# A change to a kernel

A Trainium2 kernel in raw Bass for eight cores. Each change is traced through the code before it is run; then its result is given, and at the end why.

## The inputs

From the reference program:

~~~python
D_MODEL = 1024
BATCH = 4
SEQ = 4096
DEPTH = 1
MIX_WIDTH = D_MODEL
CONV_WIDTH = MIX_WIDTH // 2
CONV_KERNEL = 31
GM_WIDTH = MIX_WIDTH - CONV_WIDTH
GM_HEADS = 8
GM_HEAD_DIM = GM_WIDTH // GM_HEADS
CHUNK = 128
IN_COLS = 2 * CONV_WIDTH + 2 * GM_WIDTH
MEM_LEN = 256
XA_HEADS = 4
XA_HEAD_DIM = D_MODEL // XA_HEADS
FFN_HIDDEN = ((8 * D_MODEL // 3 + 255) // 256) * 256
RMS_EPS = 1e-6
LN_EPS = 1e-5
def setup_inputs(seed: int = 0) -> dict:
    key = jax.random.key(seed)
    ks = jax.random.split(key, 24)
    f32 = jnp.float32
    def nrm(k, shape, scale):
        return jax.random.normal(k, shape, f32) * scale
    def gain(k, n):
        return jnp.ones((n,), f32) + 0.05 * jax.random.normal(k, (n,), f32)
    return {
        "x": nrm(ks[0], (BATCH, SEQ, D_MODEL), 1.0),
        "mem": nrm(ks[1], (BATCH, MEM_LEN, D_MODEL), 1.0),
        "norm_mix_g": gain(ks[2], D_MODEL),
        "w_in": nrm(ks[3], (D_MODEL, IN_COLS), D_MODEL ** -0.5),
        "b_in": nrm(ks[4], (IN_COLS,), 0.02),
        "conv_w": nrm(ks[5], (CONV_KERNEL, CONV_WIDTH), CONV_KERNEL ** -0.5),
        "conv_b": nrm(ks[6], (CONV_WIDTH,), 0.02),
        "conv_ln_g": gain(ks[7], CONV_WIDTH),
        "conv_ln_b": nrm(ks[8], (CONV_WIDTH,), 0.02),
        "gm_ln_g": gain(ks[9], GM_WIDTH),
        "gm_ln_b": nrm(ks[10], (GM_WIDTH,), 0.02),
        "gm_w_s": nrm(ks[11], (GM_HEADS, CHUNK, CHUNK), CHUNK ** -0.5),
        "gm_b_s": jnp.ones((GM_HEADS, CHUNK), f32) + 0.1 * jax.random.normal(ks[12], (GM_HEADS, CHUNK), f32),
        "w_out": nrm(ks[13], (MIX_WIDTH, D_MODEL), MIX_WIDTH ** -0.5),
        "norm_xa_g": gain(ks[14], D_MODEL),
        "mem_norm_g": gain(ks[15], D_MODEL),
        "xa_wq": nrm(ks[16], (D_MODEL, D_MODEL), D_MODEL ** -0.5),
        "xa_wkv": nrm(ks[17], (D_MODEL, 2 * D_MODEL), D_MODEL ** -0.5),
        "xa_wo": nrm(ks[18], (D_MODEL, D_MODEL), D_MODEL ** -0.5),
        "norm_ffn_g": gain(ks[19], D_MODEL),
        "ffn_w_gate_up": nrm(ks[20], (D_MODEL, 2 * FFN_HIDDEN), D_MODEL ** -0.5),
        "ffn_w_down": nrm(ks[21], (FFN_HIDDEN, D_MODEL), FFN_HIDDEN ** -0.5),
        "final_norm_g": gain(ks[22], D_MODEL),
    }
~~~

## The kernel

This version passes the check below. Parts that the changes do not touch are left out, as marked.

~~~python
import numpy as np
import concourse.bass as bass
import concourse.mybir as mybir
from concourse.bass_utils import run_bass_kernel_spmd
F32 = mybir.dt.float32
BF16 = mybir.dt.bfloat16
AF = mybir.ActivationFunctionType
ALU = mybir.AluOpType
NCORES = 8
D = 1024
TOK = 2048
NSUB = TOK // 128
MEM = 256
HID = 2816
FFN_GROUPS = [(0, 6), (6, 6), (12, 5), (17, 5)]
GMAX = 6
NT1 = TOK // 512
KCONV = 31
RMS_EPS = 1e-6
LN_EPS = 1e-5
SCALE = 256 ** -0.5
HEADS = 4
NT2 = TOK // 512
STEPS = [(gi, t) for gi in range(len(FFN_GROUPS)) for t in range(NT2)]
def following(i, r):
    if i + 1 == len(STEPS):
        return None
    if i + 2 == len(STEPS):
        return {1: 0, 2: 1, 4: 2, 5: 3, 6: 4}.get(r)
    return r if r < FFN_GROUPS[STEPS[i + 1][0]][1] else None
class Flag:
    def __init__(self, nc, name, tables):
        self.sem = nc.alloc_semaphore(name)
        self.n = 0
        self.known = tables.get(name, {})
        self.at = {}
        tables[name] = self.at
    def hit(self, *key):
        self.n += 1
        self.at[key] = self.n
        return 1
    def count(self, *key):
        return self.known.get(key, 1)
class Bank:
    def __init__(self, nc, i, half):
        self.half = half
        self.t = half[:, (i % 4) * 512:(i % 4 + 1) * 512]
        self.full = nc.alloc_semaphore("bank%d_full" % i)
        self.out = nc.alloc_semaphore("bank%d_out" % i)
        self.n = 0
    def f32(self, n=512):
        return self.t[:, 0:n]
    def b16(self):
        return self.t.bitcast(BF16)
class Ring:
    def __init__(self, banks):
        self.banks = banks
        self.i = 0
        self.where = {}
    def take(self, *key):
        b = self.banks[self.i % len(self.banks)]
        self.i += 1
        self.where[key] = (b, b.n)
        b.n += 1
        return self.where[key]
    def take4(self, *key):
        self.i = (self.i + 3) // 4 * 4
        return [self.take(*key, j) for j in range(4)]
    def find(self, *key):
        return self.where[key]
class Ctx:
    pass
def rows_landed(eng, k, n):
    eng.wait_ge(k.tr_hs[n % 4], 16 * (n // 4 + 1))
def early3(g):
    return {NSUB - 5: (0,), NSUB - 4: (1, 2), NSUB - 3: (3,)}.get(g, ())
def weights_landed(eng, k, g):
    eng.wait_ge(k.tr_P[g % 2], 16 * (g // 2 + 1))
KB = 1024
def declare(nc, tables):
    k = Ctx()
    def din(name, shape):
        return nc.dram_tensor(name, list(shape), F32, kind="ExternalInput").ap()
    k.x_d = din("x", [TOK, D])
    k.xh_d = din("xh", [32, D])
    k.mem_d = din("mem", [MEM, D])
    k.w_in_d = din("w_in", [D, 2048])
    k.w_out_d = din("w_out", [D, D])
    k.wqT_d = din("wqT", [D, D])
    k.wkv_d = din("xa_wkv", [D, 2 * D])
    k.wo_d = din("xa_wo", [D, D])
    k.wgu_d = din("ffn_w_gate_up", [D, 2 * HID])
    k.wd_d = din("ffn_w_down", [HID, D])
    k.g_mix_d = din("norm_mix_g", [D])
    k.g_xa_d = din("norm_xa_g", [D])
    k.g_ffn_d = din("norm_ffn_g", [D])
    k.g_fin_d = din("final_norm_g", [D])
    k.g_mem_d = din("mem_norm_g", [D])
    k.bv_d = din("bv", [512])
    k.vec_d = din("vec", [128, 40])
    k.tz_d = din("tz", [128, 4, 32, 2, 32])
    k.wst_d = din("wst", [128, 8, 128])
    k.mask_d = din("maskT", [128, 8, 128])
    k.bs_d = din("bs_rep", [128, 4, 128])
    k.ident_d = din("ident", [128, 128])
    k.out_d = nc.dram_tensor("out", [TOK, D], F32, kind="ExternalOutput").ap()
    def load(name):
        return nc.alloc_semaphore("ld_" + name)
    k.ld_ident, k.ld_vec, k.ld_gb1, k.ld_bs, k.ld_bv = (load(n) for n in ("ident", "vec", "gb1", "bs", "bv"))
    k.ld_x = [load("x%d" % g) for g in range(NSUB)]
    k.ld_xh, k.ld_wst, k.ld_mask = load("xh"), load("wst"), load("mask")
    k.ld_win = {n: load("win_" + n) for n in ("a0", "a1", "g0", "g1", "uv")}
    k.ld_tz = [load("tz%d" % i) for i in range(2)]
    k.ld_wout = load("wout")
    k.ld_wk, k.ld_wv, k.ld_wq, k.ld_wo = load("wk"), load("wv"), load("wq"), load("wo")
    k.ld_msb, k.ld_gbm, k.ld_gb2, k.ld_gb3, k.ld_gbf = (load(n) for n in ("msb", "gbm", "gb2", "gb3", "gbf"))
    k.ld_wg = [load("wg%d" % i) for i in range(4)]
    k.ld_wu = [load("wu%d" % i) for i in range(4)]
    k.ld_wd = [load("wd%d" % i) for i in range(4)]
    k.st_out = [nc.alloc_semaphore("st_out%d" % i) for i in range(4)]
    k.st_last = nc.alloc_semaphore("st_last")
    k.tr_hs = [nc.alloc_semaphore("tr_hs%d" % i) for i in range(4)]
    k.tr_P = [nc.alloc_semaphore("tr_P%d" % i) for i in range(2)]
    def flag(name):
        return Flag(nc, name, tables)
    k.ones, k.wsT, k.kc = flag("ones_made"), flag("wsT_made"), flag("kc_made")
    k.zero, k.tbd_p, k.tbd_v = flag("toeplitz_zeroed"), flag("toeplitz_by_pool"), flag("toeplitz_by_dve")
    k.stat, k.lnr, k.rstd = flag("sum_of_squares"), flag("log_mean_square"), flag("rstd_ready")
    k.hs = flag("scaled_rows")
    k.sigh, k.axh = flag("halo_sigmoid"), flag("halo_glu")
    k.aT = flag("glu_transposed")
    k.y, k.ysq = flag("conv_plus_bias"), flag("conv_squared")
    k.gv, k.bn, k.mv = flag("gelu_v"), flag("v_partial_moments"), flag("v_moments")
    k.lnv, k.rsv, k.vh = flag("v_log_variance"), flag("v_rstd"), flag("v_normal")
    k.lmean, k.lln, k.lrstd = flag("ln_mean"), flag("ln_log_variance"), flag("ln_rstd")
    k.sub, k.tt, k.app = flag("ln_centred"), flag("ln_scaled"), flag("ln_applied")
    k.mixg = flag("mix_gm")
    k.mx, k.ex, k.rc, k.pn = flag("row_maximum"), flag("exponentials"), flag("one_over_sum"), flag("attention_rows")
    k.yo = flag("output_rows")
    k.half = flag("half_mean_square")
    halves = [nc.alloc_psum_tensor("ps%s" % n, [128, 2048], F32) for n in "AB"]
    k.banks = [Bank(nc, i, halves[i // 4]) for i in range(8)]
    k.r1 = Ring(k.banks)
    k.r2 = Ring(k.banks)
    k.rs, k.ro, k.rb = Ring(k.banks[0:4]), Ring(k.banks[4:8]), Ring(k.banks[4:8])
    def tile(name, at, shape, dt):
        size = int(np.prod(shape[1:])) * (4 if dt == F32 else 2)
        assert at + size <= 229368 and at % 32 == 0, (name, at)
        return nc.alloc_sbuf_tensor_at("sb_" + name, list(shape), dt, offset=at)
    k.h = tile("h", 16512, [128, NSUB, D], F32)
    p = 16512 + 64 * KB
    k.identb = tile("identb", p, [128, 128], BF16)
    k.ones_b = tile("ones_b", p + 256, [128, 128], BF16)
    k.vec = tile("vec", p + 512, [128, 40], F32)
    k.stat_t = tile("stat", p + 672, [128, 4, NSUB], F32)
    k.lnr_t = tile("lnr", p + 928, [128, 4, NSUB], F32)
    k.rstd_t = tile("rstd", p + 1184, [128, 4, NSUB], F32)
    k.stath = tile("stath", p + 1440, [128, 12], F32)
    k.bn_t = [tile("bn%d" % i, p + 1504 + 96 * i, [128, 4, 6], F32) for i in range(2)]
    k.mv_t = [tile("mv%d" % i, p + 1696 + 32 * i, [128, 4, 2], F32) for i in range(2)]
    k.lnv_t = [tile("lnv%d" % i, p + 1760 + 32 * i, [128, 4], F32) for i in range(2)]
    k.rsv_t = [tile("rsv%d" % i, p + 1824 + 32 * i, [128, 4], F32) for i in range(2)]
    SM = p + 1888
    R0 = SM + 192
    R1, R2, R3, R4, R5 = R0 + 32 * KB, R0 + 48 * KB, R0 + 64 * KB, R0 + 72 * KB, R0 + 104 * KB
    R6 = R5 + 16 * KB + 256
    k.hnT1 = tile("hnT1", R0, [128, 8, TOK], BF16)
    k.w_uv = tile("w_uv", R1, [128, 8, D], BF16)
    k.w_glu = tile("w_glu", R2, [128, 8, D], BF16)
    k.tc = tile("tc", R3, [128, 2, 32, 2, 32], BF16)
    k.tbd = [tile("tbd%d" % i, R4 + 16 * KB * i, [128, 32, 2, 128], BF16) for i in range(2)]
    k.xhalo = tile("xhalo", R4 + 16 * KB, [128, D], F32)
    k.wst_f = tile("wst_f", R4 + 20 * KB, [128, 8, 128], F32)
    k.mask_f = tile("mask_f", R4 + 24 * KB, [128, 8, 128], F32)
    k.hsh = tile("hsh", R4 + 28 * KB, [128, D], BF16)
    k.aTT = tile("aTT", R5, [128, 4, 65, 32], BF16)
    k.yT = tile("yT", R5, [128, 4, 65 * 32], BF16)
    k.junk1 = tile("junk1", R6, [128, D], BF16)
    k.hs1 = [tile("hs1_%d" % i, R6 + 2 * KB + 2 * KB * i, [128, D], BF16) for i in range(2)]
    k.gb1 = tile("gb1", R6 + 6 * KB, [128, D], F32)
    k.sig_t = [tile("sig%d" % i, R6 + 10 * KB + KB * i, [128, 512], BF16) for i in range(2)]
    k.a_t = [tile("a%d" % i, R6 + 12 * KB + KB * i, [128, 512], BF16) for i in range(2)]
    k.hnTh = tile("hnTh", R6 + 14 * KB, [128, 8, 32], BF16)
    k.wsT_t = tile("wsT", R6 + 14 * KB + 512, [128, 8, 128], BF16)
    k.kc_t = tile("kc", R6 + 16 * KB + 512, [128, 4, 128], F32)
    k.bv = tile("bv", R6 + 18 * KB + 512, [128, 512], F32)
    k.sigh_t = tile("sigh", R6 + 20 * KB + 512, [128, 4, 32], BF16)
    k.ah_t = tile("ah", R6 + 20 * KB + 768, [128, 4, 32], BF16)
    k.ytmp = [tile("ytmp%d" % i, R6 + 10 * KB + 2 * KB * i, [128, 512], F32) for i in range(2)]
    k.gz = [tile("gz%d" % i, R6 + 6 * KB + 2 * KB * i, [128, 512], F32) for i in range(2)]
    k.gv_t = tile("gv", R3, [128, 8, 512], BF16)
    k.u_t = tile("u", R6 + 10 * KB, [128, 4, 512], BF16)
    k.tgm = [tile("tgm%d" % i, R6 + 2 * KB + 2 * KB * i, [128, 512], F32) for i in range(2)]
    k.w_out = tile("w_out", R4, [128, 8, D], BF16)
    k.gm_t = tile("gm", R4 + 16 * KB, [128, 4, TOK], BF16)
    k.ysq_t = [tile("ysq%d" % i, R2 + 4 * KB * i, [128, 4, 512], BF16) for i in range(2)]
    k.lnm = [tile("ln_mean%d" % i, R2 + 8 * KB + 2 * KB * i, [128, 512], F32) for i in range(2)]
    k.lns = [tile("ln_rstd%d" % i, R2 + 12 * KB + 2 * KB * i, [128, 512], F32) for i in range(2)]
    k.t1 = [tile("t1_%d" % i, R0 + 16 * KB + 4 * KB * i, [128, 512], F32) for i in range(4)]
    k.wk = tile("wk", R0, [128, 8, D], BF16)
    k.wv = tile("wv", R0 + 16 * KB, [128, 8, D], BF16)
    k.wqT = tile("wqT", R1, [128, 8, D], BF16)
    k.wo = tile("wo", R2, [128, 8, D], BF16)
    k.msb = tile("msb", R3, [128, 2, D], F32)
    k.KT = tile("KT", R4 + 44 * KB, [128, 8, MEM], BF16)
    k.VT = tile("VT", R0 + 68 * KB, [128, 8, MEM], BF16)
    k.A_t = tile("A", R0, [128, 8, D], BF16)
    k.B_t = tile("B", R0 + 16 * KB, [128, 8, D], BF16)
    k.gbm = tile("gbm", R6 + 10 * KB, [128, D], F32)
    k.mnT = tile("mnT", R6 + 10 * KB, [128, 8, MEM], BF16)
    k.hs2 = [tile("hs2_%d" % i, R6 + 10 * KB + 2 * KB * i, [128, D], BF16) for i in range(4)]
    k.junk2 = tile("junk2", R6, [128, D], BF16)
    k.gb2 = tile("gb2", R6 + 2 * KB, [128, D], F32)
    k.hnT2 = [tile("hnT2_%d" % i, R4 + 36 * KB + 2 * KB * i, [128, 8, 128], BF16) for i in range(4)]
    k.PT = [tile("PT%d" % i, R4 + 44 * KB + 2 * KB * i, [128, 8, 128], BF16) for i in range(2)]
    k.P = [tile("P%d" % i, R6 + 6 * KB + 2 * KB * i, [128, HEADS, MEM], BF16) for i in range(2)]
    k.nmax_t = [tile("nmax%d" % i, SM + 32 * i, [128, HEADS], F32) for i in range(2)]
    k.den_t = [tile("den%d" % i, SM + 64 + 32 * i, [128, HEADS], F32) for i in range(2)]
    k.rden_t = [tile("rden%d" % i, SM + 128 + 32 * i, [128, HEADS], F32) for i in range(2)]
    k.wg = [tile("wg0", R4, [128, 8, GMAX * 128], BF16), None]
    k.wu = [tile("wu0", R4 + 12 * KB, [128, 8, GMAX * 128], BF16), None]
    k.wd = [tile("wd0", R4 + 24 * KB, [128, GMAX, D], BF16), None]
    k.hnT3 = tile("hnT3", R0 + 36 * KB, [128, 8, TOK], BF16)
    k.wg[1] = tile("wg1", R0, [128, 8, GMAX * 128], BF16)
    k.wu[1] = tile("wu1", R0 + 12 * KB, [128, 8, GMAX * 128], BF16)
    k.wd[1] = tile("wd1", R0 + 24 * KB, [128, GMAX, D], BF16)
    k.gb3 = tile("gb3", R0 + 68 * KB, [128, D], F32)
    k.gbf = tile("gbf", R6 + 2 * KB, [128, D], F32)
    k.junk3 = k.junk2
    k.hs3 = k.hs2
    k.yb = [tile("yb%d" % j, R4 + 4 * KB * j, [128, D], F32) for j in range(4)]
    k.sgb = [tile("sg%d" % i, R6 + 6 * KB + 2 * KB * i, [128, 512], F32) for i in range(2)]
# ... lines 233 to 235 left out
    def rows(g):
        sp.dma_start(out=k.h[:, g, :], in_=k.x_d[g * 128:(g + 1) * 128, :]).then_inc(k.ld_x[g], 16)
# ... lines 238 to 263 left out
    def rows_transposed2(g):
        sp.wait_ge(k.hs.sem, k.hs.count(1, g))
        if g >= 4:
            for hf in range(2):
                b, n = k.rs.find("S", g - 4, hf)
                sp.wait_ge(b.full, n + 1)
        sp.dma_start_transpose(out=k.hnT2[g % 4][:], in_=k.hs2[(g + 2) % 4][:]).then_inc(k.tr_hs[g % 4], 16)
    def rows_transposed3(g):
        sp.wait_ge(k.hs.sem, k.hs.count(2, g))
        sp.dma_start_transpose(out=k.hnT3[:, :, g * 128:(g + 1) * 128],
                               in_=k.hs3[(g + 2) % 4][:]).then_inc(k.tr_hs[g % 4], 16)
    def weights_transposed(g):
        sp.wait_ge(k.pn.sem, k.pn.count(g))
        if g >= 2:
            for hf in range(2):
                b, n = k.ro.find("O", g - 2, hf)
                sp.wait_ge(b.full, n + 1)
        sp.dma_start_transpose(out=k.PT[g % 2][:],
                               in_=k.P[g % 2][:].rearrange("p h m -> p (h m)")).then_inc(k.tr_P[g % 2], 16)
# ... lines 283 to 311 left out
def load_group(pool, k, gi):
    c0, G = FFN_GROUPS[gi]
    bi = gi % 2
    wgu = k.wgu_d.rearrange("(k p) n -> p k n", p=128)
    pool.dma_start(out=k.wg[bi][:, :, 0:G * 128], in_=wgu[:, :, c0 * 128:(c0 + G) * 128]).then_inc(k.ld_wg[gi], 16)
    pool.dma_start(out=k.wu[bi][:, :, 0:G * 128],
                   in_=wgu[:, :, HID + c0 * 128:HID + (c0 + G) * 128]).then_inc(k.ld_wu[gi], 16)
    pool.dma_start(out=k.wd[bi][:, 0:G, :],
                   in_=k.wd_d[c0 * 128:(c0 + G) * 128, :].rearrange("(g p) n -> p g n", p=128)).then_inc(k.ld_wd[gi], 16)
def expand(eng, k, flag, ch):
    for q in range(4):
        if q > 0:
            eng.wait_ge(flag.sem, flag.count(ch, q - 1))
        i = eng.tensor_copy(out=k.tbd[ch % 2][32 * q:32 * q + 32, :, :, 32 * q:32 * q + 32],
                            in_=k.tc[32 * q:32 * q + 32, ch % 2, :, :, :])
        i.then_inc(flag.sem, flag.hit(ch, q))
def pool_program(pool, k):
    w_in_v = k.w_in_d.rearrange("(k p) n -> p k n", p=128)
# ... lines 330 to 356 left out
    def conv_squares(t):
        pool.wait_ge(k.y.sem, k.y.count(3, t))
        if t >= 2:
            b, n = k.r1.find("Eq", t - 2)
            pool.wait_ge(b.full, n + 1)
        for c in range(4):
            src = k.yT[:, c, 32 + 512 * t:32 + 512 * (t + 1)]
            i = pool.tensor_tensor(out=k.ysq_t[t % 2][:, c, :], in0=src, in1=src, op=ALU.mult)
            i.then_inc(k.ysq.sem, k.ysq.hit(t, c))
    def mixed(t):
        for c in range(4):
            b, n = k.r1.find("mix", t, c)
            pool.wait_ge(b.out, n + 1)
            b, n = k.r1.find("u", t, c)
            pool.wait_ge(b.out, n + 1)
            i = pool.tensor_tensor(out=k.gm_t[:, c, 512 * t:512 * (t + 1)], in0=k.tgm[c % 2][:], in1=k.u_t[:, c, :],
                                   op=ALU.mult)
            i.then_inc(k.mixg.sem, k.mixg.hit(t, c))
    conv_squares(0)
# ... lines 376 to 404 left out
def pe_program(pe, k):
    def group(b, n, out, pairs):
        if n:
            pe.wait_ge(b.out, n)
        m = len(pairs)
        for j, (l, r) in enumerate(pairs):
            i = pe.matmul(out, lhsT=l, rhs=r, start=(j == 0), stop=(j == m - 1))
        i.then_inc(b.full, 1)
    def transposes(ring, key, src):
        b, n = ring.take(*key)
        if n:
            pe.wait_ge(b.out, n)
        pv = b.b16()
        for c in range(len(src)):
            i = pe.transpose(out=pv[:, c * 128:(c + 1) * 128], in_=src[c], identity=k.identb[:])
        i.then_inc(b.full, 1)
    def made(ring, *key):
        b, n = ring.find(*key)
        pe.wait_ge(b.out, n + 1)
    def rows(hs):
        return [hs[:, c * 128:(c + 1) * 128] for c in range(8)]
    def A1(t, s):
        g = 4 * t + s
        pe.wait_ge(k.hs.sem, k.hs.count(0, g))
        transposes(k.r1, ("A1", g), rows(k.hs1[g % 2]))
    def hn1(q, t):
        return k.hnT1[:, q, 512 * t:512 * (t + 1)]
    def glu_gate(t, c):
        pe.wait_ge(k.ld_win["g%d" % (c // 2)], 16)
        b, n = k.r1.take("glu", t, "g", c)
        group(b, n, b.f32(), [(k.w_glu[:, q, 512 + c * 128:512 + (c + 1) * 128], hn1(q, t)) for q in range(8)])
    def glu_value(t, c):
        pe.wait_ge(k.ld_win["a%d" % (c // 2)], 16)
        b, n = k.r1.take("glu", t, "a", c)
        group(b, n, b.f32(), [(k.w_glu[:, q, c * 128:(c + 1) * 128], hn1(q, t)) for q in range(8)])
    def halo():
        made(k.r1, "halo")
        for nm, c0 in (("g", 512), ("a", 0)):
            b, n = k.r1.take("haloglu", nm)
            if n:
                pe.wait_ge(b.out, n)
            for c in range(4):
                for q in range(8):
                    i = pe.matmul(b.t[:, c * 32:(c + 1) * 32], lhsT=k.w_glu[:, q, c0 + c * 128:c0 + (c + 1) * 128],
                                  rhs=k.hnTh[:, q, :], start=(q == 0), stop=(q == 7))
            i.then_inc(b.full, 1)
# ... lines 451 to 511 left out
    def v(t):
        for s in range(4):
            b, n = k.r1.take("v", t, s)
            at = 512 * t + 128 * s
            group(b, n, b.f32(), [(k.hnT1[:, q, at:at + 128], k.w_uv[:, q, 512:1024]) for q in range(8)])
    def u(t):
        for c in range(4):
            b, n = k.r1.take("u", t, c)
            group(b, n, b.f32(), [(k.w_uv[:, q, c * 128:(c + 1) * 128], hn1(q, t)) for q in range(8)])
    def mix(t):
# ... lines 522 to 525 left out
        for s in range(4):
            b, n = four[s]
            pe.wait_ge(k.vh.sem, k.vh.count(t, s))
            for hd in range(8):
                i = pe.matmul(b.t[(hd % 2) * 64:(hd % 2 + 1) * 64, (hd // 2) * 128:(hd // 2 + 1) * 128],
                              lhsT=k.gv_t[:, 4 * (t % 2) + s, hd * 64:(hd + 1) * 64], rhs=k.wsT_t[:, hd, :],
                              start=True, stop=True)
            i.then_inc(b.full, 1)
    def conv_sums(t):
        pe.wait_ge(k.y.sem, k.y.count(3, t))
        b, n = k.r1.take("Es", t)
        group(b, n, b.f32(), [(k.ones_b[:], k.yT[:, c, 32 + 512 * t:32 + 512 * (t + 1)]) for c in range(4)])
        pe.wait_ge(k.ysq.sem, k.ysq.count(t, 3))
        b, n = k.r1.take("Eq", t)
        group(b, n, b.f32(), [(k.ones_b[:], k.ysq_t[t % 2][:, c, :]) for c in range(4)])
    def project(t, s):
        pe.wait_ge(k.app.sem, k.app.count(t, 3))
        pe.wait_ge(k.mixg.sem, k.mixg.count(t, 3))
        pe.wait_ge(k.ld_wout, 16)
        at = 512 * t + 128 * s
        for hf in range(2):
            b, n = k.r1.take("W", t, s, hf)
            group(b, n, b.f32(), [(k.yT[:, q, 32 + at:32 + at + 128] if q < 4 else k.gm_t[:, q - 4, at:at + 128],
                                   k.w_out[:, q, hf * 512:(hf + 1) * 512]) for q in range(8)])
# ... lines 550 to 589 left out
    def memory(nm, w):
        for j in range(4):
            b, n = k.r2.take(nm, j)
            if n:
                pe.wait_ge(b.out, n)
            for dc in (2 * j, 2 * j + 1):
                for q in range(8):
                    i = pe.matmul(b.t[:, (dc % 2) * MEM:(dc % 2 + 1) * MEM], lhsT=w[:, q, dc * 128:(dc + 1) * 128],
                                  rhs=k.mnT[:, q, :], start=(q == 0), stop=(q == 7))
            i.then_inc(b.full, 1)
    def gate_up(i, c):
        gi, t = STEPS[i]
        bi = gi % 2
        for nm, w in (("G", k.wg[bi]), ("U", k.wu[bi])):
            b, n = k.r2.take(nm, i, c)
            group(b, n, b.f32(), [(w[:, q, c * 128:(c + 1) * 128], k.hnT3[:, q, t * 512:(t + 1) * 512])
                                  for q in range(8)])
# ... lines 607 to 623 left out
    def scores(g):
        rows_landed(pe, k, g)
        for hf in range(2):
            b, n = k.rs.take("S", g, hf)
            group(b, n, b.f32(), [(k.hnT2[g % 4][:, q, :], k.A_t[:, q, hf * 512:(hf + 1) * 512]) for q in range(8)])
    def output(g):
        weights_landed(pe, k, g)
        for hf in range(2):
            b, n = k.ro.take("O", g, hf)
            group(b, n, b.f32(), [(k.PT[g % 2][:, j, :], k.B_t[:, j, hf * 512:(hf + 1) * 512]) for j in range(8)])
# ... lines 634 to 665 left out
    for i, (gi, t) in enumerate(STEPS):
        G = FFN_GROUPS[gi][1]
# ... lines 668 to 686 left out
def act_program(act, k):
    def bias(i):
        return k.vec[:, i:i + 1]
    def full(ring, *key):
        b, n = ring.find(*key)
        act.wait_ge(b.full, n + 1)
        return b
    def out(ring, *key):
        b, n = ring.find(*key)
        act.wait_ge(b.out, n + 1)
    def squares(si, g, junk):
        act.wait_ge(k.stat.sem, k.stat.n)
        i = act.activation(out=junk[:], in_=k.h[:, g, :], func=AF.Square, accum_out=k.stat_t[:, si, g:g + 1])
        i.then_inc(k.stat.sem, k.stat.hit(si, g))
    def finish(si, lo, hi):
        act.wait_ge(k.stat.sem, k.stat.count(si, hi - 1))
        i = act.activation(out=k.lnr_t[:, si, lo:hi], in_=k.stat_t[:, si, lo:hi], func=AF.Ln, scale=1.0 / D, bias=RMS_EPS)
        i.then_inc(k.lnr.sem, k.lnr.hit(si, hi))
        act.wait_ge(k.lnr.sem, k.lnr.count(si, hi))
        i = act.activation(out=k.rstd_t[:, si, lo:hi], in_=k.lnr_t[:, si, lo:hi], func=AF.Exp, scale=-0.5)
        i.then_inc(k.rstd.sem, k.rstd.hit(si, hi))
    def finish_h(lo, n, key, np_=128):
        act.wait_ge(k.stat.sem, k.stat.count(key))
        i = act.activation(out=k.stath[0:np_, 4 + lo:4 + lo + n], in_=k.stath[0:np_, lo:lo + n], func=AF.Ln, scale=1.0 / D,
                           bias=RMS_EPS)
        i.then_inc(k.lnr.sem, k.lnr.hit(key))
        act.wait_ge(k.lnr.sem, k.lnr.count(key))
        i = act.activation(out=k.stath[0:np_, 8 + lo:8 + lo + n], in_=k.stath[0:np_, 4 + lo:4 + lo + n], func=AF.Exp, scale=-0.5)
        i.then_inc(k.rstd.sem, k.rstd.hit(key))
    def stats1(t):
        if t == 0:
            half_stats1(0)
            half_stats1(2)
        else:
            for s in range(4):
                act.wait_ge(k.ld_x[4 * t + s], 16)
                squares(0, 4 * t + s, k.junk1)
            finish(0, 4 * t, 4 * t + 4)
    def half_stats1(g):
        for s in range(2):
            act.wait_ge(k.ld_x[g + s], 16)
            squares(0, g + s, k.junk1)
        finish(0, g, g + 2)
    def sigmoid(t, c):
        if c >= 2:
            out(k.r1, "glu", t, "a", c - 2)
        elif t > 0:
            out(k.r1, "glu", t - 1, "a", c + 2)
        b = full(k.r1, "glu", t, "g", c)
        i = act.activation(out=k.sig_t[c % 2][:], in_=b.f32(), func=AF.Sigmoid, bias=bias(4 + c))
        i.then_inc(b.out, 1)
    stats1(0)
    act.wait_ge(k.ld_vec, 16)
    sigmoid(0, 0)
    sigmoid(0, 1)
    half_stats1(4)
    sigmoid(0, 2)
    half_stats1(6)
    sigmoid(0, 3)
    stats1(2)
    act.wait_ge(k.ld_xh, 16)
    act.wait_ge(k.stat.sem, k.stat.n)
    i = act.activation(out=k.junk1[0:32, :], in_=k.xhalo[0:32, :], func=AF.Square, accum_out=k.stath[0:32, 0:1])
    i.then_inc(k.stat.sem, k.stat.hit("halo"))
    finish_h(0, 1, "halo", 32)
    for t in range(1, NT1):
        for c in range(4):
            sigmoid(t, c)
            if t == 2 and c == 0:
                b = full(k.r1, "haloglu", "g")
                for j in range(4):
                    i = act.activation(out=k.sigh_t[:, j, :], in_=b.t[:, j * 32:(j + 1) * 32], func=AF.Sigmoid,
                                       bias=bias(4 + j))
                    if j < 3:
                        i.then_inc(k.sigh.sem, k.sigh.hit(j))
                    else:
                        i.then_inc(b.out, 1)
            if t + 2 < NT1:
                act.wait_ge(k.ld_x[4 * t + 8 + c], 16)
                squares(0, 4 * t + 8 + c, k.junk1)
        if t + 2 < NT1:
            finish(0, 4 * t + 8, 4 * t + 12)
    for ch in range(4):
        for t in range(NT1):
            out(k.r1, "C", ch, t)
            i = act.activation(out=k.yT[:, ch, 32 + 512 * t:32 + 512 * (t + 1)], in_=k.ytmp[(4 * ch + t) % 2][:],
                               func=AF.Identity, bias=bias(16 + ch))
            i.then_inc(k.y.sem, k.y.hit(ch, t))
    def gelu_v(t):
        for s in range(4):
            out(k.r1, "v", t, s)
            if t >= 2:
                full(k.r1, "mix", t - 2, s)
            elif t == 0 and s == 0:
                act.wait_ge(k.tbd_v.sem, k.tbd_v.count(3, 3))
            i = act.activation(out=k.gv_t[:, 4 * (t % 2) + s, :], in_=k.gz[s % 2][:], func=AF.Gelu_apprx_tanh)
            i.then_inc(k.gv.sem, k.gv.hit(t, s))
    def gelu_u(t):
        for c in range(4):
            b = full(k.r1, "u", t, c)
            if t > 0:
                act.wait_ge(k.mixg.sem, k.mixg.count(t - 1, c))
            elif c == 0:
                act.wait_ge(k.y.sem, k.y.count(3, 3))
            i = act.activation(out=k.u_t[:, c, :], in_=b.f32(), func=AF.Gelu_apprx_tanh, bias=bias(8 + c))
            i.then_inc(b.out, 1)
    def rstd_v(t):
        act.wait_ge(k.mv.sem, k.mv.count(t, 3))
        if t >= 2:
            act.wait_ge(k.vh.sem, k.vh.count(t - 2, 3))
        i = act.activation(out=k.lnv_t[t % 2][:], in_=k.mv_t[t % 2][:, :, 1], func=AF.Ln, bias=LN_EPS)
        i.then_inc(k.lnv.sem, k.lnv.hit(t))
        act.wait_ge(k.lnv.sem, k.lnv.count(t))
        i = act.activation(out=k.rsv_t[t % 2][:], in_=k.lnv_t[t % 2][:], func=AF.Exp, scale=-0.5)
        i.then_inc(k.rsv.sem, k.rsv.hit(t))
    def ln_moments(t):
        b = full(k.r1, "Es", t)
        if t >= 2:
            act.wait_ge(k.tt.sem, k.tt.count(t - 2, 3))
        else:
            full(k.r1, "glu", NT1 - 1, "a", 3)
        i = act.activation(out=k.lnm[t % 2][:], in_=b.f32(), func=AF.Copy, scale=1.0 / 512)
        i.then_inc(k.lmean.sem, k.lmean.hit(t))
        i = act.activation(out=k.lns[t % 2][:], in_=b.f32(), func=AF.Square, scale=1.0 / 512)
        i.then_inc(b.out, 1)
    def ln_rstd(t):
        out(k.r1, "Eq", t)
        i = act.activation(out=k.lns[t % 2][:], in_=k.lns[t % 2][:], func=AF.Ln, bias=LN_EPS)
        i.then_inc(k.lln.sem, k.lln.hit(t))
        act.wait_ge(k.lln.sem, k.lln.count(t))
        i = act.activation(out=k.lns[t % 2][:], in_=k.lns[t % 2][:], func=AF.Exp, scale=-0.5)
        i.then_inc(k.lrstd.sem, k.lrstd.hit(t))
    def ln_apply(t):
        for c in range(4):
            act.wait_ge(k.tt.sem, k.tt.count(t, c))
            i = act.activation(out=k.yT[:, c, 32 + 512 * t:32 + 512 * (t + 1)], in_=k.t1[c][:], func=AF.Silu,
                               scale=bias(20 + c), bias=bias(24 + c))
            i.then_inc(k.app.sem, k.app.hit(t, c))
    def squares_mix(t, lo=0, hi=4):
        for s in range(lo, hi):
            out(k.r1, "W", t, s, 0)
            out(k.r1, "W", t, s, 1)
            squares(1, 4 * t + s, k.junk1)
    gelu_v(0)
    rstd_v(0)
    gelu_u(0)
    gelu_v(1)
    rstd_v(1)
    gelu_u(1)
    ln_moments(0)
    gelu_v(2)
    rstd_v(2)
    ln_rstd(0)
    gelu_u(2)
    ln_moments(1)
    gelu_v(3)
    ln_apply(0)
    rstd_v(3)
    ln_rstd(1)
    gelu_u(3)
    ln_apply(1)
    squares_mix(0)
    ln_moments(2)
    ln_rstd(2)
    finish(1, 0, 4)
    ln_apply(2)
    squares_mix(1, 0, 3)
    ln_moments(3)
    squares_mix(1, 3)
    ln_rstd(3)
    finish(1, 4, 8)
    ln_apply(3)
    act.wait_ge(k.ld_msb, 16)
    for mc in range(2):
        act.wait_ge(k.stat.sem, k.stat.n)
        i = act.activation(out=k.junk1[:], in_=k.msb[:, mc, :], func=AF.Square, accum_out=k.stath[:, 2 + mc:3 + mc])
        i.then_inc(k.stat.sem, k.stat.hit("mem" if mc else "mem0"))
    finish_h(2, 2, "mem")
    squares_mix(2)
    finish(1, 8, 12)
    squares_mix(3, 0, 2)
    for mc in range(2):
        b = full(k.r1, "mem", mc)
        i = act.activation(out=k.mnT[:, :, mc * 128:(mc + 1) * 128], in_=b.b16().rearrange("p (c t) -> p c t", c=8),
                           func=AF.Copy)
        i.then_inc(b.out, 1)
    squares_mix(3, 2)
    finish(1, 12, 16)
    for j in range(4):
        b = full(k.r2, "KT", j)
        i = act.activation(out=k.KT[:, 2 * j:2 * j + 2, :], in_=b.f32().rearrange("p (c m) -> p c m", c=2), func=AF.Copy)
        i.then_inc(b.out, 1)
    for q in range(8):
        b = full(k.r2, "A", q, 0)
        act.activation(out=k.A_t[:, q, 0:512], in_=b.f32(), func=AF.Copy, scale=SCALE).then_inc(b.out, 1)
    def exponentials(g):
        for hd in range(HEADS):
            b, n = k.rs.find("S", g, hd // 2)
            act.wait_ge(k.mx.sem, k.mx.count(g, hd // 2))
            if g >= 2 and hd == 0:
                act.wait_ge(k.pn.sem, k.pn.count(g - 2))
                weights_landed(act, k, g - 2)
            i = act.activation(out=k.P[g % 2][:, hd, :], in_=b.t[:, (hd % 2) * MEM:(hd % 2 + 1) * MEM], func=AF.Exp,
                               bias=k.nmax_t[g % 2][:, hd:hd + 1], accum_out=k.den_t[g % 2][:, hd:hd + 1])
            if hd % 2 == 0:
                i.then_inc(k.ex.sem, k.ex.hit(g, hd))
            else:
                i.then_inc(b.out, 1)
    def squares_out(g):
        out(k.ro, "O", g, 0)
        out(k.ro, "O", g, 1)
        squares(2, g, k.junk2)
        if g % 4 == 3:
            finish(2, g - 3, g + 1)
    exponentials(0)
    for j in range(8):
        b = full(k.rb, "B", j, 0)
        act.activation(out=k.B_t[:, j, 0:512], in_=b.f32(), func=AF.Copy).then_inc(b.out, 1)
    exponentials(1)
    for g in range(NSUB):
        if g + 2 < NSUB:
            exponentials(g + 2)
        squares_out(g)
    order = [(i, c) for i in range(len(STEPS)) for c in range(FFN_GROUPS[STEPS[i][0]][1])]
    def gate(i, c):
        m = order.index((i, c))
        b = full(k.r2, "G", i, c)
        if m >= 2:
            out(k.r2, "U", *order[m - 2])
        act.activation(out=k.sgb[m % 2][:], in_=b.f32(), func=AF.Silu).then_inc(b.out, 1)
    def last_stats(g):
        i, s = len(STEPS) - NT2 + g // 4, g % 4
        out(k.r2, "DN", i, s, 0)
        out(k.r2, "DN", i, s, 1)
        squares(3, g, k.junk3)
    def last_row_stats():
        g = NSUB - 1
        out(k.r2, "DN", len(STEPS) - 1, 3, 0)
        act.wait_ge(k.stat.sem, k.stat.n)
        i = act.activation(out=k.junk3[:, 0:512], in_=k.h[:, g, 0:512], func=AF.Square, accum_out=k.stath[:, 0:1])
        i.then_inc(k.stat.sem, k.stat.hit("first_half"))
        act.wait_ge(k.stat.sem, k.stat.count("first_half"))
        i = act.activation(out=k.stath[:, 1:2], in_=k.stath[:, 0:1], func=AF.Copy, scale=1.0 / D, bias=RMS_EPS)
        i.then_inc(k.half.sem, k.half.hit())
        out(k.r2, "DN", len(STEPS) - 1, 3, 1)
        i = act.activation(out=k.junk3[:, 512:1024], in_=k.h[:, g, 512:1024], func=AF.Square,
                           accum_out=k.stat_t[:, 3, g:g + 1])
        i.then_inc(k.stat.sem, k.stat.hit(3, g))
        act.wait_ge(k.half.sem, k.half.count())
        act.wait_ge(k.stat.sem, k.stat.count(3, g))
        i = act.activation(out=k.lnr_t[:, 3, g:g + 1], in_=k.stat_t[:, 3, g:g + 1], func=AF.Ln, scale=1.0 / D,
                           bias=k.stath[:, 1:2])
        i.then_inc(k.lnr.sem, k.lnr.hit(3, g + 1))
        act.wait_ge(k.lnr.sem, k.lnr.count(3, g + 1))
        i = act.activation(out=k.rstd_t[:, 3, g:g + 1], in_=k.lnr_t[:, 3, g:g + 1], func=AF.Exp, scale=-0.5)
        i.then_inc(k.rstd.sem, k.rstd.hit(3, g + 1))
    for c in range(6):
# ... lines 944 to 960 left out
def dve_program(dve, k):
    def bias(i):
        return k.vec[:, i:i + 1]
    def full(ring, *key):
        b, n = ring.find(*key)
        dve.wait_ge(b.full, n + 1)
        return b
    def out(ring, *key):
        b, n = ring.find(*key)
        dve.wait_ge(b.out, n + 1)
    dve.wait_ge(k.ld_gb1, 16)
    def scaled1(g):
        dve.wait_ge(k.rstd.sem, k.rstd.count(0, g // 2 * 2 + 2 if g < 8 else g // 4 * 4 + 4))
        if g >= 2:
            full(k.r1, "A1", g - 2)
        i = dve.scalar_tensor_tensor(out=k.hs1[g % 2][:], in0=k.h[:, g, :], scalar=k.rstd_t[:, 0, g:g + 1],
                                     in1=k.gb1[:], op0=ALU.mult, op1=ALU.mult)
        i.then_inc(k.hs.sem, k.hs.hit(0, g))
    def transposed1(g):
        b = full(k.r1, "A1", g)
        i = dve.tensor_copy(out=k.hnT1[:, :, g * 128:(g + 1) * 128].bitcast(F32),
                            in_=b.f32().rearrange("p (c t) -> p c t", c=8))
        i.then_inc(b.out, 1)
    def glu(t, c):
# ... lines 985 to 988 left out
        elif t > 0:
            dve.wait_ge(k.aT.sem, k.aT.count(t - 1, c + 2))
        i = dve.scalar_tensor_tensor(out=k.a_t[c % 2][:], in0=b.f32(), scalar=bias(c), in1=k.sig_t[c % 2][:],
                                     op0=ALU.add, op1=ALU.mult)
        i.then_inc(b.out, 1)
        out(k.r1, "glu", t, "a", c)
# ... lines 995 to 997 left out
    def halo_rows():
        dve.wait_ge(k.rstd.sem, k.rstd.count("halo"))
        i = dve.scalar_tensor_tensor(out=k.hsh[0:32, :], in0=k.xhalo[0:32, :], scalar=k.stath[0:32, 8:9],
                                     in1=k.gb1[0:32, :], op0=ALU.mult, op1=ALU.mult)
        i.then_inc(k.hs.sem, k.hs.hit("halo"))
    def halo_transposed():
        b = full(k.r1, "halo")
        i = dve.tensor_copy(out=k.hnTh[:].rearrange("p c t -> p (c t)").bitcast(F32), in_=b.f32(128))
        i.then_inc(b.out, 1)
    def halo_glu():
# ... lines 1008 to 1010 left out
        for c in range(4):
            i = dve.scalar_tensor_tensor(out=k.ah_t[:, c, :], in0=b.t[:, c * 32:(c + 1) * 32], scalar=bias(c),
                                         in1=k.sigh_t[:, c, :], op0=ALU.add, op1=ALU.mult)
            if c < 3:
                i.then_inc(k.axh.sem, k.axh.hit(c))
# ... lines 1016 to 1018 left out
        dve.wait_ge(k.axh.sem, k.axh.count(2))
        i = dve.tensor_scalar(out=k.ah_t[:], in0=k.ah_t[:], scalar1=k.vec[:, 36:37], scalar2=None, op0=ALU.mult)
        i.then_inc(k.axh.sem, k.axh.hit("masked"))
        dve.wait_ge(k.axh.sem, k.axh.count("masked"))
# ... lines 1023 to 1045 left out
    for t in range(1, NT1):
        nxt = 4 * t + 4
        more = t + 1 < NT1
        for c in range(4):
# ... lines 1050 to 1055 left out
                transposed1(nxt + 2)
                transposed1(nxt + 3)
            if t == 1 and c == 2:
                halo_rows()
            glu(t, c)
            if c == 0 and more:
                scaled1(nxt + 1)
                transposed1(nxt)
            if c == 1 and more:
                scaled1(nxt + 2)
            if t == 1 and c == 0:
                dve.wait_ge(k.ld_wst, 16)
                dve.wait_ge(k.ld_mask, 16)
                i = dve.tensor_tensor(out=k.wsT_t[:], in0=k.wst_f[:], in1=k.mask_f[:], op=ALU.mult)
                i.then_inc(k.wsT.sem, k.wsT.hit())
            if t == 1 and c == 3:
                halo_transposed()
            if t == 2 and c == 0:
                halo_glu()
            if t == 2 and c == 2:
                dve.wait_ge(k.ld_bs, 16)
                b = full(k.r1, "rowsum")
                for j in range(4):
                    i = dve.scalar_tensor_tensor(out=k.kc_t[:, j, :], in0=b.t[:, j * 128:(j + 1) * 128],
                                                 scalar=bias(32 + j), in1=k.kc_t[:, j, :], op0=ALU.mult, op1=ALU.add)
                    if j < 3:
                        i.then_inc(k.kc.sem, k.kc.hit(j))
                    else:
                        i.then_inc(b.out, 1)
    dve.wait_ge(k.aT.sem, k.aT.count(NT1 - 1, 3))
    for ch in range(4):
        for t in range(NT1):
            if t == 0:
                for j in range(4):
                    b = full(k.r1, "C", ch, j)
            m = 4 * ch + t
            if m >= 2:
                dve.wait_ge(k.y.sem, k.y.count((m - 2) // 4, (m - 2) % 4))
            b, n = k.r1.find("C", ch, t)
            i = dve.transpose(out=k.ytmp[m % 2][:].rearrange("p (b t) -> p b t", t=32),
                              in_=b.half[:].rearrange("p (r b) -> p b r", b=64)[:, 16 * t:16 * t + 16, :])
            i.then_inc(b.out, 1)
        if ch < 2:
            if ch == 0:
                dve.wait_ge(k.ld_tz[1], 16)
            expand(dve, k, k.tbd_v, ch + 2)
    def v_rows(t):
        for s in range(4):
            b = full(k.r1, "v", t, s)
            if s >= 2:
                dve.wait_ge(k.gv.sem, k.gv.count(t, s - 2))
            elif t > 0:
                dve.wait_ge(k.gv.sem, k.gv.count(t - 1, s + 2))
            i = dve.tensor_tensor(out=k.gz[s % 2][:], in0=b.f32(), in1=k.bv[:], op=ALU.add)
            i.then_inc(b.out, 1)
            if s > 0:
                v_moments(t, s - 1)
        v_moments(t, 3)
    def v_moments(t, s):
        dve.wait_ge(k.gv.sem, k.gv.count(t, s))
        if t >= 2 and s == 0:
            dve.wait_ge(k.vh.sem, k.vh.count(t - 2, 3))
            dve.wait_ge(k.mv.sem, k.mv.count(t - 2, 3))
        i = dve.bn_stats(out=k.bn_t[t % 2][:, s, :], in_=k.gv_t[:, 4 * (t % 2) + s, :])
        i.then_inc(k.bn.sem, k.bn.hit(t, s))
        dve.wait_ge(k.bn.sem, k.bn.count(t, s))
        i = dve.bn_aggr(out=k.mv_t[t % 2][:, s, :], in_=k.bn_t[t % 2][:, s, :])
        i.then_inc(k.mv.sem, k.mv.hit(t, s))
    def v_normal(t):
        dve.wait_ge(k.rsv.sem, k.rsv.count(t))
        for s in range(4):
            gv = k.gv_t[:, 4 * (t % 2) + s, :]
            i = dve.tensor_scalar(out=gv, in0=gv, scalar1=k.mv_t[t % 2][:, s, 0:1], scalar2=k.rsv_t[t % 2][:, s:s + 1],
                                  op0=ALU.subtract, op1=ALU.mult)
            i.then_inc(k.vh.sem, k.vh.hit(t, s))
    def mixed(t):
        for j in range(4):
            full(k.r1, "mix", t, j)
        for c in range(4):
            b, n = k.r1.find("mix", t, c)
            if c >= 2:
                dve.wait_ge(k.mixg.sem, k.mixg.count(t, c - 2))
            elif t > 0:
                dve.wait_ge(k.mixg.sem, k.mixg.count(t - 1, c + 2))
            i = dve.scalar_tensor_tensor(out=k.tgm[c % 2][:].rearrange("p (s t) -> p s t", s=4),
                                         in0=b.half[:].rearrange("p (s c t) -> p c s t", s=4, c=4)[:, c],
                                         scalar=bias(28 + c),
                                         in1=k.kc_t[:, c, :].unsqueeze(1).broadcast_to([128, 4, 128]),
                                         op0=ALU.mult, op1=ALU.add)
            i.then_inc(b.out, 1)
    def variance(t):
        b = full(k.r1, "Eq", t)
        out(k.r1, "Es", t)
        i = dve.scalar_tensor_tensor(out=k.lns[t % 2][:], in0=b.f32(), scalar=1.0 / 512, in1=k.lns[t % 2][:],
                                     op0=ALU.mult, op1=ALU.subtract)
        i.then_inc(b.out, 1)
    def ln_scale(t):
        dve.wait_ge(k.lmean.sem, k.lmean.count(t))
        if t == 0:
            full(k.r1, "u", 1, 3)
        for c in range(4):
            if t > 0:
                dve.wait_ge(k.app.sem, k.app.count(t - 1, c))
            i = dve.tensor_tensor(out=k.t1[c][:], in0=k.yT[:, c, 32 + 512 * t:32 + 512 * (t + 1)],
                                  in1=k.lnm[t % 2][:], op=ALU.subtract)
            i.then_inc(k.sub.sem, k.sub.hit(t, c))
            if c == 0:
                dve.wait_ge(k.lrstd.sem, k.lrstd.count(t))
            dve.wait_ge(k.sub.sem, k.sub.count(t, c))
            i = dve.tensor_tensor(out=k.t1[c][:], in0=k.t1[c][:], in1=k.lns[t % 2][:], op=ALU.mult)
            i.then_inc(k.tt.sem, k.tt.hit(t, c))
    def accumulate(ring, key, g, hf):
        b = full(ring, *key)
        i = dve.tensor_tensor(out=k.h[:, g, hf * 512:(hf + 1) * 512], in0=b.f32(), in1=k.h[:, g, hf * 512:(hf + 1) * 512],
                              op=ALU.add)
        i.then_inc(b.out, 1)
    def projected(t):
        for s in range(4):
            for hf in range(2):
                accumulate(k.r1, ("W", t, s, hf), 4 * t + s, hf)
    def scaled2(g):
        dve.wait_ge(k.rstd.sem, k.rstd.count(1, g // 4 * 4 + 4))
        if g >= 4:
            rows_landed(dve, k, g - 4)
        elif g < 2:
            full(k.r1, "mem", g)
        else:
            full(k.r2, "VT", 3)
        i = dve.scalar_tensor_tensor(out=k.hs2[(g + 2) % 4][:], in0=k.h[:, g, :], scalar=k.rstd_t[:, 1, g:g + 1],
                                     in1=k.gb2[:], op0=ALU.mult, op1=ALU.mult)
        i.then_inc(k.hs.sem, k.hs.hit(1, g))
    dve.wait_ge(k.ld_bv, 16)
    v_rows(0)
    v_normal(0)
    v_rows(1)
    mixed(0)
    v_normal(1)
    variance(0)
    v_rows(2)
    mixed(1)
    v_normal(2)
    variance(1)
    v_rows(3)
    ln_scale(0)
    mixed(2)
    v_normal(3)
    ln_scale(1)
    projected(0)
    mixed(3)
    variance(2)
    ln_scale(2)
    projected(1)
    variance(3)
    ln_scale(3)
    projected(2)
    dve.wait_ge(k.ld_gbm, 16)
    dve.wait_ge(k.rstd.sem, k.rstd.count("mem"))
    dve.wait_ge(k.mixg.sem, k.mixg.count(NT1 - 1, 3))
    for mc in range(2):
        i = dve.scalar_tensor_tensor(out=k.hs2[mc + 2][:], in0=k.msb[:, mc, :], scalar=k.stath[:, 10 + mc:11 + mc],
                                     in1=k.gbm[:], op0=ALU.mult, op1=ALU.mult)
        i.then_inc(k.hs.sem, k.hs.hit("mem", mc))
    projected(3)
    dve.wait_ge(k.ld_gb2, 16)
    scaled2(0)
    scaled2(1)
    for q in range(8):
        b = full(k.r2, "A", q, 1)
        i = dve.tensor_scalar(out=k.A_t[:, q, 512:1024], in0=b.f32(), scalar1=SCALE, scalar2=None, op0=ALU.mult)
        i.then_inc(b.out, 1)
    for j in range(4):
        b = full(k.r2, "VT", j)
        i = dve.tensor_copy(out=k.VT[:, 2 * j:2 * j + 2, :], in_=b.f32().rearrange("p (c m) -> p c m", c=2))
        i.then_inc(b.out, 1)
    scaled2(2)
    scaled2(3)
    def maxima(g):
        for hf in range(2):
            b = full(k.rs, "S", g, hf)
            if g >= 2:
                out(k.rs, "S", g - 2, 1)
            i = dve.tensor_reduce(out=k.nmax_t[g % 2][:, 2 * hf:2 * hf + 2], in_=b.f32().rearrange("p (h m) -> p h m", h=2),
                                  axis=mybir.AxisListType.X, op=ALU.max, negate=True)
            i.then_inc(k.mx.sem, k.mx.hit(g, hf))
    def normal(g):
        out(k.rs, "S", g, 0)
        out(k.rs, "S", g, 1)
        dve.wait_ge(k.ex.sem, k.ex.count(g, 2))
        if g >= 2:
            dve.wait_ge(k.pn.sem, k.pn.count(g - 2))
        i = dve.reciprocal(out=k.rden_t[g % 2][:], in_=k.den_t[g % 2][:])
        i.then_inc(k.rc.sem, k.rc.hit(g))
        dve.wait_ge(k.rc.sem, k.rc.count(g))
        for hd in range(HEADS):
            p = k.P[g % 2][:, hd, :]
            i = dve.tensor_scalar(out=p, in0=p, scalar1=k.rden_t[g % 2][:, hd:hd + 1], scalar2=None, op0=ALU.mult)
            i.then_inc(k.pn.sem, k.pn.hit(g) if hd == HEADS - 1 else k.pn.hit(g, hd))
    def scaled3(g):
        dve.wait_ge(k.rstd.sem, k.rstd.count(2, g // 4 * 4 + 4))
        rows_landed(dve, k, 16 + g - 4)
        i = dve.scalar_tensor_tensor(out=k.hs3[(g + 2) % 4][:], in0=k.h[:, g, :], scalar=k.rstd_t[:, 2, g:g + 1],
                                     in1=k.gb3[:], op0=ALU.mult, op1=ALU.mult)
        i.then_inc(k.hs.sem, k.hs.hit(2, g))
    maxima(0)
    maxima(1)
    for j in range(8):
        b = full(k.rb, "B", j, 1)
        dve.tensor_copy(out=k.B_t[:, j, 512:1024], in_=b.f32()).then_inc(b.out, 1)
        if j == 1:
            normal(0)
    dve.wait_ge(k.ld_gb3, 16)
    for g in range(NSUB):
        if g + 1 < NSUB:
            normal(g + 1)
        if g + 4 < NSUB:
# ... lines 1271 to 1278 left out
    def hidden(i, c):
        m = order.index((i, c))
        out(k.r2, "G", i, c)
        b = full(k.r2, "U", i, c)
        dve.tensor_tensor(out=k.hmid[i % 2][:, c, :], in0=b.f32(), in1=k.sgb[m % 2][:], op=ALU.mult).then_inc(b.out, 1)
    def rows_out(g):
        dve.wait_ge(k.rstd.sem, k.rstd.count(3, g + 1 if g >= NSUB - 4 else g // 2 * 2 + 2))
        if g >= 4:
            dve.wait_ge(k.st_out[g % 4], 16 * (g // 4))
        i = dve.scalar_tensor_tensor(out=k.yb[g % 4][:], in0=k.h[:, g, :], scalar=k.rstd_t[:, 3, g:g + 1], in1=k.gbf[:],
                                     op0=ALU.mult, op1=ALU.mult)
        i.then_inc(k.yo.sem, k.yo.hit(g))
    def last_row_out():
        g = NSUB - 1
        dve.wait_ge(k.rstd.sem, k.rstd.count(3, g + 1))
        dve.wait_ge(k.st_out[g % 4], 16 * (g // 4))
        for hf in range(2):
            half = slice(hf * 512, (hf + 1) * 512)
            i = dve.scalar_tensor_tensor(out=k.yb[g % 4][:, half], in0=k.h[:, g, half], scalar=k.rstd_t[:, 3, g:g + 1],
                                         in1=k.gbf[:, half], op0=ALU.mult, op1=ALU.mult)
            i.then_inc(k.yo.sem, k.yo.hit(g, hf))
    for g in range(4, 8):
# ... lines 1301 to 1323 left out
def emit(tables):
    nc = bass.Bass("TRN2", target_bir_lowering=False)
    k = declare(nc, tables)
    pe_program(nc.tensor, k)
    act_program(nc.scalar, k)
    dve_program(nc.vector, k)
    pool_program(nc.gpsimd, k)
    sync_program(nc.sync, k)
    return nc
def build_nc():
    tables = {}
    emit(tables)
    return emit(tables)
def make_in_maps(inputs):
# ... lines 1338 to 1340 left out
    B, SEQ, _ = x.shape
# ... lines 1342 to 1344 left out
    def pp(v):
        return np.ascontiguousarray(v.reshape(-1, 128).T)
# ... lines 1347 to 1371 left out
    for core in range(NCORES):
# ... lines 1373 to 1375 left out
        if t0 == 0:
            xh = np.zeros((32, D), np.float32)
            flag = 0.0
        else:
            xh = x[b, t0 - 32:t0]
            flag = 1.0
        vec = np.zeros((128, 40), np.float32)
        vec[:, :36] = vec_base
        vec[:, 36] = flag
        m = dict(shared)
        m.update(x=np.ascontiguousarray(xs), xh=np.ascontiguousarray(xh), mem=mem[b], vec=vec)
        in_maps.append(m)
    return in_maps, (B, SEQ, per_b)
def kernel(**inputs):
    in_maps, (B, SEQ, per_b) = make_in_maps(inputs)
    nc = build_nc()
    res = run_bass_kernel_spmd(nc, in_maps, core_ids=list(range(NCORES)))
    out = np.empty((B, SEQ, D), np.float32)
    for core in range(NCORES):
        b, part = divmod(core, per_b)
        out[b, part * TOK:(part + 1) * TOK] = res.results[core]["out"]
    return out
~~~

## The check

Each version is built for the chip and then run in the instruction-level simulator with its race detector on. The run must end, and the outputs must be finite and agree with the reference within bounds. A version can fail by a data race, a semaphore race, a deadlock, NaN or inf, wrong values, a read of memory that it has not written, or a refusal by the build. The simulator fills memory that was never written with NaN and refuses most reads of bytes that still belong to an earlier tile.

## Change 1, to the kernel above

~~~diff
--- before.py
+++ after.py
@@ -132,6 +132,7 @@
     k.y, k.ysq = flag("conv_plus_bias"), flag("conv_squared")
     k.gv, k.bn, k.mv = flag("gelu_v"), flag("v_partial_moments"), flag("v_moments")
     k.lnv, k.rsv, k.vh = flag("v_log_variance"), flag("v_rstd"), flag("v_normal")
+    k.nmv = flag("v_shift")
     k.lmean, k.lln, k.lrstd = flag("ln_mean"), flag("ln_log_variance"), flag("ln_rstd")
     k.sub, k.tt, k.app = flag("ln_centred"), flag("ln_scaled"), flag("ln_applied")
     k.mixg = flag("mix_gm")
@@ -160,6 +161,7 @@
     k.mv_t = [tile("mv%d" % i, p + 1696 + 32 * i, [128, 4, 2], F32) for i in range(2)]
     k.lnv_t = [tile("lnv%d" % i, p + 1760 + 32 * i, [128, 4], F32) for i in range(2)]
     k.rsv_t = [tile("rsv%d" % i, p + 1824 + 32 * i, [128, 4], F32) for i in range(2)]
+    k.nmv_t = [tile("nmv%d" % i, p + 1888 + 32 * i, [128, 4], F32) for i in range(2)]
     SM = p + 1888
     R0 = SM + 192
     R1, R2, R3, R4, R5 = R0 + 32 * KB, R0 + 48 * KB, R0 + 64 * KB, R0 + 72 * KB, R0 + 104 * KB
@@ -799,6 +801,12 @@
         act.wait_ge(k.lnv.sem, k.lnv.count(t))
         i = act.activation(out=k.rsv_t[t % 2][:], in_=k.lnv_t[t % 2][:], func=AF.Exp, scale=-0.5)
         i.then_inc(k.rsv.sem, k.rsv.hit(t))
+        act.wait_ge(k.nmv.sem, k.nmv.count(t))
+        for s in range(4):
+            gv = k.gv_t[:, 4 * (t % 2) + s, :]
+            i = act.activation(out=gv, in_=gv, func=AF.Identity, scale=k.rsv_t[t % 2][:, s:s + 1],
+                               bias=k.nmv_t[t % 2][:, s:s + 1])
+            i.then_inc(k.vh.sem, k.vh.hit(t, s))
     def ln_moments(t):
         b = full(k.r1, "Es", t)
         if t >= 2:
@@ -1122,12 +1130,11 @@
         i = dve.bn_aggr(out=k.mv_t[t % 2][:, s, :], in_=k.bn_t[t % 2][:, s, :])
         i.then_inc(k.mv.sem, k.mv.hit(t, s))
     def v_normal(t):
+        dve.wait_ge(k.mv.sem, k.mv.count(t, 3))
         dve.wait_ge(k.rsv.sem, k.rsv.count(t))
-        for s in range(4):
-            gv = k.gv_t[:, 4 * (t % 2) + s, :]
-            i = dve.tensor_scalar(out=gv, in0=gv, scalar1=k.mv_t[t % 2][:, s, 0:1], scalar2=k.rsv_t[t % 2][:, s:s + 1],
-                                  op0=ALU.subtract, op1=ALU.mult)
-            i.then_inc(k.vh.sem, k.vh.hit(t, s))
+        i = dve.scalar_tensor_tensor(out=k.nmv_t[t % 2][:], in0=k.mv_t[t % 2][:, :, 0], scalar=-1.0, in1=k.rsv_t[t % 2][:],
+                                     op0=ALU.mult, op1=ALU.mult)
+        i.then_inc(k.nmv.sem, k.nmv.hit(t))
     def mixed(t):
         for j in range(4):
             full(k.r1, "mix", t, j)
@@ -1188,17 +1195,17 @@
     v_rows(0)
     v_normal(0)
     v_rows(1)
+    v_normal(1)
     mixed(0)
-    v_normal(1)
     variance(0)
     v_rows(2)
+    v_normal(2)
     mixed(1)
-    v_normal(2)
     variance(1)
     v_rows(3)
+    v_normal(3)
     ln_scale(0)
     mixed(2)
-    v_normal(3)
     ln_scale(1)
     projected(0)
     mixed(3)
~~~

### Trace

1. The hunks, in order.
- Flag `k.nmv` adds one semaphore, `v_shift`.
- `k.nmv_t` adds two [128,4] F32 tiles at `p + 1888` and `p + 1920`; `SM = p + 1888` is unchanged.
- ACT's `rstd_v(t)` gains a wait on `nmv`, four in-place Identity activations on `gv_t`, and the `vh` increments.
- DVE's `v_normal(t)` loses its four `tensor_scalar` operations, gains a wait on `mv`, and writes `nmv_t`.
- DVE's order: `v_normal(1)`, `v_normal(2)`, `v_normal(3)` move up, directly behind `v_rows` of the same t.

2. Semaphores. Printed allocations are 53 loads, 11 stores and transposes, 34 flags and 16 for banks; `nmv` makes 115. The skill's hierarchy page gives 256 on the core, of which some are reserved, so one more likely fits by this count.

3. Space and aliasing. Each `nmv` tile holds 16 bytes. `nmax_t[i]` sits at `SM + 32 * i`, so the two pairs share bytes exactly. Could `maxima(0)` overwrite a shift that ACT still needs? `maxima(0)` waits for `S` full. Those scores read `A_t`, half of which ACT writes after every `rstd_v` in its stream. DVE itself also reaches `maxima` only after waits on `W` results, which need `mixg`, hence the mix matmuls that wait on `vh`. The old bytes are consumed by then. The `nmv` bytes are written by `scalar_tensor_tensor` under that name before ACT's `nmv` wait passes.

4. Operands. `in0=k.mv_t[t % 2][:, :, 0]` is [128,4] with step 2 in F32; `in1` and `out` are [128,4] F32, all in SBUF starting at partition 0. The activation takes [128,1] scale and bias, which the ScalarE page allows. Arithmetic: rsv·v + (−mean·rsv) equals (v−mean)·rsv, the old value.

5. Hazards around the new ACT block, t=0. Can Identity overwrite `gv_t` while DVE still runs `bn_stats`? ACT waits `nmv(0)`; DVE issues that producer behind `mv.count(0, 3)`. Each `bn_aggr` follows a wait on its `bn_stats`, so all four reads are finished. Does ACT read its own `rsv_t` before it lands? `v_normal` waits `rsv.count(0)` before incrementing `nmv`, so the wait reaches back through DVE to the Exp's completion. For t=2, ACT rewrites `lnv_t[0]` and `rsv_t[0]` behind `vh.count(0, 3)`, now its own completed increments, so the earlier reads are over; `nmv_t[0]` is rewritten only after `rsv(2)`, later still.

6. Moved call, t=1. DVE: `v_rows(1)`, `v_normal(1)`, `mixed(0)`. `v_rows(1)` ends in `v_moments(1, 3)`, which waits `gv.count(1, 3)`, so ACT has passed `gelu_v(1)`. ACT's next call is `rstd_v(1)`: it waits `mv(1,3)`, which DVE has supplied, then increments `rsv`. `v_normal(1)` proceeds. ACT's `gelu_u(1)` needs `mixg(0, c)`, and DVE goes straight on to `mixed(0)`. No cycle here.

7. Moved call, t=2. DVE: `v_rows(2)`, `v_normal(2)`, `mixed(1)`. ACT: `gelu_v(2)`, `rstd_v(2)`, adjacent. `vh(0,3)` was met at t=0. `rsv(2)` comes without `mixed(1)`. No cycle.

8. Moved call, t=3. Is ACT's pair adjacent again? ACT's printed order is `gelu_v(3)`, `ln_apply(0)`, `rstd_v(3)`. DVE's new order is `v_rows(3)`, `v_normal(3)`, `ln_scale(0)`.
- `ln_apply(0)`, c=0, executes `act.wait_ge(k.tt.sem, k.tt.count(0, 0))`, value 1.
- The only increments of `tt` are in DVE's `ln_scale`; the first is `ln_scale(0)`, c=0. Until then `tt` is 0.
- DVE stands before it at `dve.wait_ge(k.rsv.sem, k.rsv.count(3))`, value 4.
- `rsv` has three increments, from t=0,1,2. The fourth is in ACT's `rstd_v(3)`, after `ln_apply(0)`.
ACT waits for `tt` from DVE, and DVE waits for `rsv` from ACT. Both streams execute in order, so neither can pass. Formerly `v_normal(3)` stood after `ln_scale(0)`, which released ACT first.

9. Could another engine supply either increment? `tt.hit` and `rsv.hit` appear only in those two functions, and each flag has its own semaphore. The first `emit` uses default counts of 1, but only the second is returned, with the true counts. The left-out `mix` and `pool_program` lines therefore cannot be relied on to break the cycle.

10. Weighing. The aliasing and same-engine suspicions are closed by the waits named above, the operand one by step 4. The cycle in step 8 does not depend on timing: once both engines arrive, ACT holds at `tt >= 1` and DVE at `rsv >= 4`. The forecast is a deadlock during the fourth v block, before any output row is stored.

Verdict before the run: it deadlocks (chance of passing: 2 in 100).

### Result

The version deadlocked.

~~~text
DeadlockException: Deadlock detected!
simulate(): machine quiescent with 5 timeline(s) still parked — deadlock:
  Core 0: ACT waits for DVE, DVE waits for ACT.
  Core 0: ACT is stuck at I-5605 (EventSemaphore, just before kernel.py:830): ln_scaled (Sem190) is 0 and must be >= 1. DVE I-6839 (TensorTensor, kernel.py:1172) would add 1, but comes 7 instructions after I-6832, where DVE is stuck; 15 more instructions would add to it.
  Core 0: DVE is stuck at I-6832 (EventSemaphore, just before kernel.py:1135): v_rstd (Sem183) is 3 and must be >= 4. ACT I-5617 (Activation, kernel.py:802) would add 1, but comes 12 instructions after I-5605, where ACT is stuck.
  Core 0: SP is stuck at I-8181 (EventSemaphore, just after kernel.py:239): bank0_full (Sem199) is 15 and must be >= 17. PE I-1468 (Matmult, kernel.py:413) would add 1, but comes 12 instructions after I-1456, where PE is stuck; 54 more instructions would add to it.
  Core 0: PE is stuck at I-1456 (EventSemaphore, just after kernel.py:413): bank3_out (Sem206) is 14 and must be >= 15. ACT I-5779 (Activation, kernel.py:885) would add 1, but comes 174 instructions after I-5605, where ACT is stuck; 54 more instructions would add to it.
  Core 0: PL is stuck at I-8100 (EventSemaphore, just before kernel.py:374): bank0_out (Sem200) is 14 and must be >= 15. ACT I-5773 (Activation, kernel.py:885) would add 1, but comes 168 instructions after I-5605, where ACT is stuck; 55 more instructions would add to it.
~~~

## Trying a fix

Step 8 found this: ACT I-5605 needs ln_scaled 1, and DVE I-6832 holds at v_rstd 3, needing 4. The early `v_normal(3)` is the fault. A repair must place `ln_scale(0)` first; directly behind it, `v_normal(3)` still precedes `mixed(2)`, as the change intended.

~~~diff
--- before.py
+++ after.py
@@ -1204,6 +1204,6 @@
     variance(1)
     v_rows(3)
+    ln_scale(0)
     v_normal(3)
-    ln_scale(0)
     mixed(2)
     ln_scale(1)
~~~

`ln_scale(0)` needs `lrstd(0)`, which ACT supplies before `gelu_u(2)`; its `tt` increments release `ln_apply(0)`. ACT then reaches `rstd_v(3)`, whose `mv` count is already met, and supplies `rsv(3)`. DVE answers with `nmv(3)`, then runs `mixed(2)` and `ln_scale(1)` for ACT's later calls. No count or space changes. The remaining risk is a fault after this point, in the new aliasing or in left-out lines that relied on `vh` coming from DVE. Chance of passing: 91 in 100.

The patched version passed the check.

The run confirms the patched order through all four blocks, the end and the outputs (not run on a chip). It cures the fault: `ln_scale(0)` now releases ACT before DVE waits for `rsv(3)`, and no wait is added. It gives up having `v_normal(3)` directly behind `v_rows(3)`; the other moved calls stay. By the code, its original place behind `mixed(2)` would also do, untested here. The try's "must place `ln_scale(0)` first" is too strong: with DVE's order left as changed, putting `rstd_v(3)` before `ln_apply(0)` in ACT's order would also break this cycle, by the code.

## Why change 1 failed

Each engine meets its waits in program order, so a wait can be met only if its producer does not stand, directly or through other engines, behind a wait that needs a later instruction of the engine that is waiting. A wait on an earlier instruction of that engine is harmless. The message bears this out. In the original order `v_normal(3)` followed `ln_scale(0)`, which had released ACT first. A chip would hang too (not run): the Trainium skill's page on debugging hangs lists unsatisfiable semaphore waits as a cause.

The trace in hindsight. The forecast was right and by the real cause. Step 8 decided it: it named both waits, their values and the order that formerly released ACT.

Recounted, 53 + 11 + 34 + 16 + 1 semaphores give 115, and each `nmv_t` tile does share its bytes with its `nmax_t` tile.

Step 9 spoke with parts of `pool_program` and `mix` unprinted. The message closes that doubt: it counts one DVE instruction and 15 more as adding to `ln_scaled`, which are the 16 increments of `ln_scale`, and a single ACT instruction as still adding to `v_rstd`. The aliasing of step 3 and the in-place writes of step 5 remain in the patched version, whose clean check supports the closings.

To carry over. When part of a calculation moves to another engine and calls are reordered on one queue, compare the call orders of both queues, and of any other queue between them, for every block. Check that no wait's producer stands, directly or through another engine, behind a wait that needs a later instruction of the engine that is waiting.
